# A change to a kernel

A Trainium2 kernel in raw Bass for eight cores. Each change is traced through the code before it is run; then its result is given, and at the end why.

## The inputs

From the reference program:

~~~python
D_MODEL = 4096
BATCH = 4
SEQ = 2048
DEPTH = 1
DEC_BATCH = 128
DEC_SEQ = 4
PAST_LEN = 16384
PAGE_SIZE = 128
N_MEM = 256
D_POOL = 3 * D_MODEL // 8
D_CONV = 3 * D_MODEL // 8
D_XATTN = D_MODEL - D_POOL - D_CONV
N_XHEADS = 4
XHEAD_DIM = D_XATTN // N_XHEADS
POOL_WINDOWS = (2, 4, 8, 16)
N_POOL_GROUPS = len(POOL_WINDOWS)
POOL_GROUP = D_POOL // N_POOL_GROUPS
POOL_STATE = max(POOL_WINDOWS) - 1
CONV_WIDTH = 31
CONV_STATE = CONV_WIDTH - 1
D_IN = 2 * D_POOL + 3 * D_CONV + 2 * D_XATTN
EPS = 1e-6
kernel_name = "pool_conv_memory_hybrid_step"
def setup_inputs(seed: int = 0) -> dict:
    key = jax.random.key(seed)
    ks = jax.random.split(key, 24)
    f32 = jnp.float32
    nrm = lambda k, shape, scale: jax.random.normal(k, shape, f32) * scale
    return {
        "x_prompt": nrm(ks[0], (BATCH, SEQ, D_MODEL), 1.0),
        "mem_prompt": nrm(ks[1], (BATCH, N_MEM, D_MODEL), 1.0),
        "x_sample": nrm(ks[2], (DEC_BATCH, DEC_SEQ, D_MODEL), 1.0),
        "cache_mem_k": nrm(ks[3], (DEPTH, DEC_BATCH, N_MEM, N_XHEADS, XHEAD_DIM), 1.0),
        "cache_mem_v": nrm(ks[4], (DEPTH, DEC_BATCH, N_MEM, N_XHEADS, XHEAD_DIM), 1.0),
        "state_pool": nrm(ks[5], (DEPTH, DEC_BATCH, POOL_STATE, D_POOL), 1.0),
        "state_conv": nrm(ks[6], (DEPTH, DEC_BATCH, CONV_STATE, D_CONV), 0.5),
        "norm_g": 1.0 + nrm(ks[7], (DEPTH, D_MODEL), 0.02),
        "mem_norm_g": 1.0 + nrm(ks[8], (DEPTH, D_MODEL), 0.02),
        "w_in": nrm(ks[9], (DEPTH, D_MODEL, D_IN), D_MODEL ** -0.5),
        "w_mem_k": nrm(ks[10], (DEPTH, D_MODEL, D_XATTN), D_MODEL ** -0.5),
        "w_mem_v": nrm(ks[11], (DEPTH, D_MODEL, D_XATTN), D_MODEL ** -0.5),
        "w_pool": nrm(ks[12], (DEPTH, N_POOL_GROUPS, POOL_GROUP, POOL_GROUP), POOL_GROUP ** -0.5),
        "pool_scale": 1.0 + nrm(ks[13], (DEPTH, D_POOL), 0.02),
        "w_dw": nrm(ks[14], (DEPTH, CONV_WIDTH, D_CONV), CONV_WIDTH ** -0.5),
        "b_dw": nrm(ks[15], (DEPTH, D_CONV), 0.01),
        "conv_ln_g": 1.0 + nrm(ks[16], (DEPTH, D_CONV), 0.02),
        "conv_ln_b": nrm(ks[17], (DEPTH, D_CONV), 0.01),
        "w_pw": nrm(ks[18], (DEPTH, D_CONV, D_CONV), D_CONV ** -0.5),
        "w_out": nrm(ks[19], (DEPTH, D_MODEL, D_MODEL), D_MODEL ** -0.5),
        "final_norm_g": 1.0 + nrm(ks[20], (D_MODEL,), 0.02),
    }
~~~

## The kernel

This version passes the check below. Parts that the changes do not touch are left out, as marked.

~~~python
import contextlib
import collections
import numpy as np
import concourse.bass as bass
import concourse.mybir as mybir
from concourse.bass_utils import run_bass_kernel_spmd
F32 = mybir.dt.float32
BF16 = mybir.dt.bfloat16
AF = mybir.ActivationFunctionType
ALU = mybir.AluOpType
AX = mybir.AxisListType
ENGS = ("pe", "act", "dve", "pool", "sp")
NCORES = 8
D = 4096
NPR = 1024
NH = 32
NS = 64
NT = NPR + NH + NS
W = NPR + NS
EPS = 1e-6
POOLW = (2, 4, 8, 16)
C_G, C_MG, C_PSC, C_BDW, C_LNG, C_LNB, C_WDW, C_INV, C_END = 0, 32, 64, 76, 88, 100, 112, 484, 548
U_U, U_GA, U_V, U_GG, U_GB, U_Q, U_GC = 0, 12, 24, 36, 48, 60, 68
NSLOT = 6
EUW = NH + NPR + 16 * 19
NBLK = 8
# ... lines 27 to 39 left out
class Sched:
# ... lines 41 to 51 left out
    def buf(self, name, spans=(), psum=False):
        b = Buf(name, spans, psum)
        for o in self.bufs:
            if o.psum == psum and any(a < y and x < c for (a, c) in b.spans for (x, y) in o.spans):
                o.alias.append(b)
                b.alias.append(o)
        if b.spans:
            self.bufs.append(b)
        return b
    def _sem(self, key):
        if key not in self.sems:
            self.sems[key] = self.stack.enter_context(self.nc.semaphore("s%d" % self.nsem))
# ... lines 64 to 71 left out
    def deps(self, eng, r, w):
        need = {}
        def add(ev):
            key, val, src = ev
            if src == eng and eng == "pe":
# ... lines 77 to 79 left out
        for b in r:
            for ev in b.w:
                add(ev)
            if b.psum:
                for ev in b.r:
                    if ev[2] != eng:
                        add(ev)
        for b in w:
            for o in [b] + b.alias:
                for ev in o.w:
                    add(ev)
                for ev in o.r:
                    add(ev)
        for key, val in need.items():
            self._wait(eng, key, val)
    def _mark(self, ev, r, w, wa):
# ... lines 96 to 100 left out
        for b in wa:
            b.w = [e for e in b.w if e[0] != ev[0]] + [ev]
    def op(self, eng, fn, r=(), w=(), wa=(), t=0.0):
        self.deps(eng, r, tuple(w) + tuple(wa))
        key = ("eng", eng)
        sem = self._sem(key)
        self.cnt[key] += 1
        fn(self.h[eng]).then_inc(sem, 1)
        self._mark((key, self.cnt[key], eng), r, w, wa)
        self.t[eng] += t
    def dma(self, eng, fn, r=(), w=(), wa=(), sembuf=None):
        self.deps(eng, r, tuple(w) + tuple(wa))
        sb = sembuf or (w[0] if w else r[0])
        if sb.dsem is None:
            self.nbuf += 1
            sb.dsem = ("dma", sb.name, self.nbuf)
        sem = self._sem(sb.dsem)
        self.cnt[sb.dsem] += 16
        fn(self.h[eng]).then_inc(sem, 16)
        self._mark((sb.dsem, self.cnt[sb.dsem], "dma"), r, w, wa)
# ... lines 121 to 125 left out
def build_program(loads_rec=None):
# ... lines 127 to 147 left out
    y_d = dout("y", [W, D])
# ... lines 149 to 154 left out
    with contextlib.ExitStack() as st:
        S = Sched(nc, st)
        ntile = [0]
        def raw(name, off, shape, dt):
# ... lines 159 to 162 left out
            size = n * (4 if dt is F32 else 2)
            assert off % 32 == 0 and BASE + off + size <= TOP, (name, off, size, TOP - BASE)
            return nc.alloc_sbuf_tensor_at("%s_%d" % (name, ntile[0]), [128] + list(shape), dt, offset=BASE + off), size
        def at(name, off, shape, dt):
            t, size = raw(name, off, shape, dt)
            return t, S.buf(name, [(off, off + size)])
        HTS = 32 * NT * 2
        HT, _ = raw("HT", 0, [32, NT], BF16)
        HTb = [S.buf("HT%d" % i, [(kc * NT * 2 + i * 256, kc * NT * 2 + min(NT, i * 128 + 128) * 2) for kc in range(32)])
               for i in range(9)]
# ... lines 173 to 179 stand in the diff
        IDB, IDb = at("IDB", o, [128], BF16)
        o += 256
        ONES, ONb = at("ONES", o, [128], BF16)
        o += 256
        NST, _ = raw("NST", o, [36], F32)
        NSTb = [S.buf("NST%d" % i) for i in range(11)]
        o += 160
        R = o
        R_SS = R + 26112
        R_YB = R + 34816
        R_AT = R + 73984
# ... lines 191 to 196 left out
        SS, SSb = at("SS", R_SS, [W], F32)
        QS, _ = raw("QS", R_SS + 4352, [W], F32)
        QSb = [S.buf("QS%d" % h, [(R_SS + 4352 + 2176 * h, R_SS + 4352 + 2176 * h + 2176)]) for h in range(2)]
        YB = []
        YBb = []
        POS = [9, 10, 11, 3, 4, 5, 6, 7, 8, 0, 1, 2]
        def y_tile(j, p):
            oo = R_YB + 4352 * p
            return (raw("YB", oo, [W], F32)[0],
                    [S.buf("YB%d_0" % j, [(oo, oo + 2048)]), S.buf("YB%d_1" % j, [(oo + 2048, oo + 4096)]),
                     S.buf("YB%d_2" % j, [(oo + 4096, oo + 4352)])])
        for j in range(12):
            t, tb = y_tile(j, j % 9)
            YB.append(t)
            YBb.append(tb)
        YF3 = [y_tile(j, 9 + j) for j in range(3)]
        EU, _ = raw("EU", R_AT, [EUW], F32)
# ... lines 214 to 220 left out
        EA, EAb = [], []
        for i in range(2):
            EA.append(raw("EA", R_EA + 4224 * i, [NH + NPR], F32)[0])
            EAb.append([S.buf("EA%d" % i, [(R_EA + 4224 * i, R_EA + 4224 * i + 4224)])])
        ESA, ESAb = at("ESA", R_EA + 8448, [16, 34], F32)
        SQ, SQb = at("SQ", R_EA + 10624, [544], F32)
        SGS = [at("SGS", R_END + 1024 + 256 * i, [NS], F32) for i in range(2)]
        HM, _ = raw("HM", R_YB + 5 * 4352, [32, 256], BF16)
# ... lines 229 to 233 left out
        for i, oo in enumerate((R_YB + 4352, R_YB + 3 * 4352)):
            XN.append(raw("XN", oo, [D], BF16)[0])
            XNb.append([S.buf("XN%d_%d" % (i, h), [(oo + 4096 * h, oo + 4096 * h + 4096)]) for h in range(2)])
        IDF, IDFb = at("IDF", R_AT, [128], F32)
        q_off = [R_Q + 2176 * c for c in range(5)] + [R_HI, R_LO, R + 78336]
        QA, _ = raw("QA", q_off[0], [5, W], BF16)
        QB, _ = raw("QB", q_off[5], [2, W], BF16)
        QC, _ = raw("QC", q_off[7], [1, W], BF16)
# ... lines 242 to 247 left out
        LNX = [at("LNX", R_SS + 2176 * POS[j], [W], BF16) for j in range(12)]
        CCB = [at("CCB", R + 52224 + 2176 * j, [W], BF16) for j in range(12)]
        c_off = [R + 80512] + q_off[0:7]
        CCC = [at("CCC", c_off[c], [W], BF16) for c in range(8)]
        SGB, SGBb = at("SGB", R + 82688, [W], F32)
        KT, KTb = at("KT", R_EA, [8, 256], BF16)
        PB, PBb = at("PB", R_EA + 4096, [4, 256], BF16)
        OS, OSb = at("OS", R_EA + 6144, [8, NS], F32)
        SM = [at("SM", R_EA + 8192 + 64 * i, [16], F32) for i in range(4)]
# ... lines 257 to 263 stand in the diff
        YT = [at("YT", R + 82688 + 2048 * i, [512], F32) for i in range(2)]
        YT += [at("YT", 65536 + 2048 * i, [512], F32) for i in range(2)]
        JK, JKb = at("JK", 65536 + 4096, [512], BF16)
        SSQ, _ = raw("SSQ", 65536 + 5120, [9, 8], F32)
# ... lines 268 to 274 stand in the diff
        PZ16 = [t.bitcast(BF16) for t in PZ]
        PS16 = [t.bitcast(BF16) for t in PS]
        PZb = [S.buf("pz%d" % i, [(i * 4096, i * 4096 + 4096)], True) for i in range(3)]
        PSb = [S.buf("ps%d" % i, [(12288 + i * 2048, 14336 + i * 2048)], True) for i in range(2)]
        PO = [(PZ[i // 2][:, (i % 2) * 512:(i % 2) * 512 + 512], S.buf("po%d" % i, [(i * 2048, i * 2048 + 2048)], True))
              for i in range(6)]
        PO += [(PS[i][:, :], S.buf("po%d" % (6 + i), [(12288 + i * 2048, 14336 + i * 2048)], True)) for i in range(2)]
# ... lines 282 to 290 left out
        recording = loads_rec is None
# ... lines 292 to 294 left out
        free_slots = collections.deque(range(NSLOT))
        load_slot = {}
        def w_fill():
            if recording:
                return
            while free_slots and wst["issue"] < len(loads):
# ... lines 301 to 303 left out
                s = free_slots.popleft()
                load_slot[k] = s
                n = 1536 if name == "pw" else 2048
                S.dma("pool", lambda e: e.dma_start(out=slots[s][0][:, 0:n], in_=LD[name][i]), w=[slots[s][1]])
        def w_get(name, i):
            k = wst["get"]
            wst["get"] += 1
            if recording:
                rec.append((name, i))
                return k % NSLOT
            assert loads[k] == (name, i) and k in load_slot, (k, loads[k], name, i)
            return load_slot[k]
# ... lines 316 to 323 stand in the diff
        def mm(out, lhsT, rhs, start, stop, r, w):
            n = 1
            for s_ in rhs.shape[1:]:
                n *= s_
            S.op("pe", lambda e: e.matmul(out, lhsT=lhsT, rhs=rhs, start=start, stop=stop), r=r, w=w, t=max(64, n) / 2400 + 0.0025)
        def sync_est(eng):
            S.t[eng] = max(S.t[eng], S.t["pe"])
        def act(out, in_, func, r, w, n, wa=(), **kw):
            S.op("act", lambda e: e.activation(out=out, in_=in_, func=func, **kw), r=r, w=w, wa=wa, t=n / 1200 + 0.25)
# ... lines 333 to 348 stand in the diff
            while bg and S.t["dve"] < until:
                try:
                    next(bg[0][1])
                except StopIteration:
                    done.add(bg[0][0])
                    bg.popleft()
        def bg_need(name):
            while bg and name not in done:
                try:
                    next(bg[0][1])
                except StopIteration:
                    done.add(bg[0][0])
                    bg.popleft()
        S.dma("sp", lambda e: e.dma_start(out=CS[:], in_=cs_d), w=[CSb])
        S.dma("sp", lambda e: e.dma_start(out=IDF[:], in_=id_d), w=[IDFb])
        S.op("dve", lambda e: e.tensor_copy(out=IDB[:], in_=IDF[:]), r=[IDFb], w=[IDb])
        S.op("dve", lambda e: e.memset(ONES[:], 1.0), w=[ONb])
        def norm_load(i, src, rows):
            b = i % 2
            S.dma("sp", lambda e: e.dma_start(out=XT[b][0][0:rows, :], in_=src), w=[XT[b][1]])
        def norm_scale(i, rows):
            b = i % 2
            xt, xtb, xn, xnb, nb = XT[b][0], XT[b][1], XN[b], XNb[b], NSTb[i]
            S.op("act", lambda e: e.activation(out=xn[0:rows, :], in_=xt[0:rows, :], func=AF.Square, accum_out=NST[0:rows, i:i + 1]),
                 r=[xtb], w=[xnb[0], xnb[1], nb])
            S.op("act", lambda e: e.activation(out=NST[0:rows, 12 + i:13 + i], in_=NST[0:rows, i:i + 1], func=AF.Sqrt, scale=1.0 / D, bias=EPS),
                 r=[nb], w=[nb])
            S.op("dve", lambda e: e.reciprocal(out=NST[0:rows, 24 + i:25 + i], in_=NST[0:rows, 12 + i:13 + i]), r=[nb], w=[nb])
            S.op("act", lambda e: e.activation(out=xn[0:rows, 0:2048], in_=xt[0:rows, 0:2048], func=AF.Copy, scale=NST[0:rows, 24 + i:25 + i]),
                 r=[xtb, nb], w=[xnb[0]])
            S.op("dve", lambda e: e.tensor_scalar(out=xn[0:rows, 2048:4096], in0=xt[0:rows, 2048:4096], scalar1=NST[0:rows, 24 + i:25 + i],
                                                  scalar2=None, op0=ALU.mult), r=[xtb, nb], w=[xnb[1]], t=2.2)
        def norm_transpose(i, rows, gcol, dst, dstb, c0, small):
            b = i % 2
            for q in range(4):
                if small:
                    k = ps()
                    t16, tb = PS16[k], PSb[k]
                else:
                    k = pz()
                    t16, tb = PZ16[k], PZb[k]
                tv = t16[:, 0:1024].rearrange("p (k n) -> p k n", k=8)
                for k in range(8):
                    kc = q * 8 + k
                    S.op("pe", lambda e, k=k, kc=kc, tv=tv: e.transpose(out=tv[:, k, 0:rows], in_=XN[b][0:rows, kc * 128:(kc + 1) * 128],
                                                                        identity=IDB[0:rows, 0:rows]), r=[XNb[b][q // 2], IDb], w=[tb], t=0.06)
                S.op("dve", lambda e, q=q, tv=tv: e.tensor_tensor(
                    out=dst[:, q * 8:(q + 1) * 8, c0:c0 + rows], in0=tv[:, :, 0:rows],
                    in1=CS[:, gcol + q * 8:gcol + q * 8 + 8][:, :, None].broadcast_to([128, 8, rows]), op=ALU.mult),
                    r=[tb, CSb], wa=[dstb], t=1.2)
        SEGB = [HTb[0:4], HTb[4:8], HTb[8:9]]
        def seg_ops(sl, half, seg, lo, zi, si, rhsb):
            view = slots[sl][0][:, :].rearrange("p (k n) -> p k n", k=16)
            for k in range(16):
                kc = half * 16 + k
                for sg in seg:
                    if sg < 2:
                        out, a, b, tb = PZ[zi][:, sg * 512:(sg + 1) * 512], sg * 512, sg * 512 + 512, PZb[zi]
                    else:
                        out, a, b, tb = PS[si][:, 0:NT - lo], lo, NT, PSb[si]
                    mm(out, view[:, k, :], HT[:, kc, a:b], kc == 0, kc == 31, [slots[sl][1]] + SEGB[sg], [tb])
        def unit(idx, lo):
            zi, si = pz(), ps()
            for half in range(2):
# ... lines 413 to 419 stand in the diff
            S.dma("sp", lambda e: e.dma_start(out=ESA[:].rearrange("p s r -> p (s r)"), in_=scin_d[j]), w=[ESAb])
        def gg_evac(j, zi, si):
            b = j % 2
            if j >= 2:
                bg_need("conv%d" % (j - 2))
            act(EA[b][:, 0:NH], PS[si][:, 0:NH], AF.Sigmoid, [PSb[si]], [EAb[b][0]], NH)
            act(SGS[b][0][:], PS[si][:, NH:NH + NS], AF.Sigmoid, [PSb[si]], [SGS[b][1]], NS)
            act(EA[b][:, NH:NH + NPR], PZ[zi][:, :], AF.Sigmoid, [PZb[zi]], [], NPR, wa=[EAb[b][0]])
        def v_evac(j, zi, si):
            b = j % 2
            ea = EAb[b][0]
            tt(EA[b][:, 0:NH], PS[si][:, 0:NH], EA[b][:, 0:NH], ALU.mult, [PSb[si], ea], [], NH, wa=[ea])
            tt(ESA[:, :, 30:34], PS[si][:, NH:NH + NS].rearrange("p (s r) -> p s r", s=16),
               SGS[b][0][:].rearrange("p (s r) -> p s r", s=16), ALU.mult, [PSb[si], SGS[b][1]], [ESAb], NS)
            tt(EA[b][:, NH:], PZ[zi][:, :], EA[b][:, NH:], ALU.mult, [PZb[zi], ea], [], NPR, wa=[ea])
            S.dma("sp", lambda e: e.dma_start(out=css_d[j], in_=ESA[:].rearrange("p s r -> p (s r)")), r=[ESAb])
            S.dma("sp", lambda e: e.dma_start(out=csp_d[j], in_=EA[b][:, NH + NPR - 30:NH + NPR]), r=[ea])
            wc = C_WDW + j * 31
            tmp = SQ[:, 0:496].rearrange("p (s k) -> p s k", s=16)
            ys = YB[j][:, NPR:W].rearrange("p (s r) -> p s r", s=16)
            for t_ in range(4):
                tt(tmp, ESA[:, :, t_:t_ + 31], CS[:, wc:wc + 31][:, None, :].broadcast_to([128, 16, 31]), ALU.mult, [ESAb, CSb], [SQb], 496)
                S.op("dve", lambda e, t_=t_: e.tensor_reduce(out=ys[:, :, t_:t_ + 1], in_=tmp, axis=AX.X, op=ALU.add),
                     r=[SQb], w=[YBb[j][2]], t=0.65)
            ts(ys, ys, col(C_BDW + j), None, ALU.add, None, [YBb[j][2], CSb], [YBb[j][2]], NS)
            if j < 11:
                esa_load(j + 1)
            bg.append(("conv%d" % j, conv_gen(j)))
        def sq_half(j, h):
            a, b = h * 544, h * 544 + 544
            act(SQ[:], YB[j][:, a:b], AF.Square, YBb[j], [SQb], 544)
        def sq_add(j, h):
            a, b = h * 544, h * 544 + 544
            if j == 0:
                S.op("dve", lambda e: e.tensor_copy(out=QS[:, a:b], in_=SQ[:]), r=[SQb], w=[QSb[h]], t=0.6)
            else:
                tt(QS[:, a:b], QS[:, a:b], SQ[:], ALU.add, [SQb, QSb[h]], [QSb[h]], 544)
# ... lines 457 to 475 stand in the diff
            else:
                tt(SS[:], SS[:], YB[j][:], ALU.add, YBb[j] + [SSb], [SSb], W)
            yield
            sq_add(j, 0)
            sq_half(j, 1)
            sq_add(j, 1)
            if j < 3:
                S.dma("sp", lambda e: e.dma_start(out=y_d[128 * j:128 * j + 128, 0:W], in_=YB[j][:]), r=YBb[j], w=[spb[j]])
            yield
        spb = [S.buf("sp%d" % j) for j in range(3)]
        def eus_load(j):
            S.dma("sp", lambda e: e.dma_start(out=EU[:, NH + NPR:], in_=spin_d[j]), w=[EUs])
        def u_evac(j, zi, si):
            g = j // 3
            wdt = POOLW[g]
            es = EU[:, NH + NPR:].rearrange("p (s r) -> p s r", s=16)
            acopy(EU[:, 0:NH], PS[si][:, 0:NH], [PSb[si]], [EUp], NH)
            acopy(es[:, :, 15:19], PS[si][:, NH:NH + NS].rearrange("p (s r) -> p s r", s=16), [PSb[si]], [], NS, wa=[EUs])
            acopy(EU[:, NH:NH + NPR], PZ[zi][:, :], [PZb[zi]], [], NPR, wa=[EUp])
            S.dma("sp", lambda e: e.dma_start(out=pss_d[j], in_=EU[:, NH + NPR:]), r=[EUs])
            S.dma("sp", lambda e: e.dma_start(out=psp_d[j], in_=EU[:, NH + NPR - 15:NH + NPR]), r=[EUp])
            sync_est("dve")
            S.t["dve"] += 1.0
            src, srcb = EU, [EUp, EUs]
            for l in range(1, g + 2):
# ... lines 501 to 503 left out
                tt(d_[:, lo:EUW], src[:, lo:EUW], src[:, lo - off:EUW - off], ALU.add, srcb, [db_], EUW)
                src, srcb = d_, [db_]
            pl, plb = PL[j % 3]
            stt(pl[:, 0:NPR], src[:, NH:NH + NPR], 1.0 / wdt, EU[:, NH:NH + NPR], ALU.mult, ALU.subtract, srcb + [EUp], [plb], NPR)
            ic = C_INV + g * 16
            tt(T16[:], src[:, NH:NH + 16], CS[:, ic:ic + 16], ALU.mult, srcb + [CSb], [T16b], 16)
            tt(pl[:, 0:16], T16[:], EU[:, NH:NH + 16], ALU.subtract, [T16b, EUp], [plb], 16)
            stt(pl[:, NPR:W].rearrange("p (s r) -> p s r", s=16), src[:, NH + NPR:].rearrange("p (s r) -> p s r", s=16)[:, :, 15:19],
                1.0 / wdt, es[:, :, 15:19], ALU.mult, ALU.subtract, srcb + [EUs], [plb], NS)
            if j < 11:
                eus_load(j + 1)
        def wp_load(g):
            S.dma("pool", lambda e: e.dma_start(out=WP[:].rearrange("p a b -> p (a b)"), in_=w_pool_d[g]), w=[WPb])
        def ga_evac(j, zi, si):
            act(SGt[:, NPR:W], PS[si][:, 0:NS], AF.Silu, [PSb[si]], [SGtb], NS)
            act(SGt[:, 0:NPR], PZ[zi][:, :], AF.Silu, [PZb[zi]], [], NPR, wa=[SGtb])
        def mix(j):
            g, dj = j // 3, j % 3
            z, s = pz(), ps()
            for cc in range(3):
                for sg, (a, b) in enumerate(((0, 512), (512, 1024), (1024, W))):
                    out, tb = (PZ[z][:, a:b], PZb[z]) if sg < 2 else (PS[s][:, 0:NS], PSb[s])
                    mm(out, WP[:, cc, dj * 128:(dj + 1) * 128], PL[cc][0][:, a:b], cc == 0, cc == 2, [WPb, PL[cc][1]], [tb])
            sync_est("dve")
            stt(CCA[j][0][:, NPR:W], PS[s][:, 0:NS], col(C_PSC + j), SGt[:, NPR:W], ALU.mult, ALU.mult, [PSb[s], SGtb, CSb], [CCA[j][1]], NS)
            stt(CCA[j][0][:, 0:NPR], PZ[z][:, :], col(C_PSC + j), SGt[:, 0:NPR], ALU.mult, ALU.mult, [PZb[z], SGtb, CSb], [CCA[j][1]], NPR)
# ... lines 530 to 532 left out
        def k_unit(c):
            z = pz()
            for half in range(2):
                sl = w_get("mk", 2 * c + half)
                view = slots[sl][0][:, :].rearrange("p (k n) -> p k n", k=16)
                for k in range(16):
                    kc = half * 16 + k
                    mm(PZ[z][:, 0:256], view[:, k, :], HM[:, kc, :], kc == 0, kc == 31, [slots[sl][1]] + HMb, [PZb[z]])
# ... lines 541 to 543 left out
            acopy(kst[:], PZ[z][:, 0:256], [PZb[z]], [kb], 256)
            S.dma("sp", lambda e: e.dma_start(out=mk_d[c], in_=kst[:]), r=[kb], wa=[mkb], sembuf=kb)
        def v_unit(v):
            z = pz()
            for q in range(4):
                sl = w_get("mv", 4 * v + q)
                view = slots[sl][0][:, :].rearrange("p (k n) -> p k n", k=8)
                for k in range(8):
                    kc = q * 8 + k
                    for m in range(2):
                        mm(PZ[z][:, m * 512:m * 512 + 256], HM[:, kc, m * 128:(m + 1) * 128], view[:, k, :], kc == 0, kc == 31,
                           [slots[sl][1], HMb[m]], [PZb[z]])
                w_release(sl)
            for m in range(2):
                kst, kb = KST[nkst[0] % 2]
                nkst[0] += 1
                acopy(kst[:], PZ[z][:, m * 512:m * 512 + 256], [PZb[z]], [kb], 256)
                S.dma("sp", lambda e, m=m, kst=kst: e.dma_start(out=mv_d[m * 128:(m + 1) * 128, v * 256:(v + 1) * 256], in_=kst[:]),
                      r=[kb], wa=[mvb], sembuf=kb)
# ... lines 563 to 589 left out
        def first_seg(u, seg, lo, zi, si):
            for half in range(2):
                seg_ops(fs[2 * u + half], half, (seg,), lo, zi, si, None)
# ... lines 593 to 612 left out
        for s_ in fs[2:4]:
            w_release(s_)
        sync_est("dve")
        v_evac(0, 1, 1)
        first_seg(2, 2, NPR, 2, 0)
        for s_ in fs[4:6]:
            w_release(s_)
        u_evac(0, 2, 0)
# ... lines 621 to 626 stand in the diff
        def flush_mix():
            while pend:
                mix(pend.pop(0))
        def run_unit(kind, i):
            if TRACE:
                print("%8.1f dve %8.1f bg %d  %s %d" % (S.t["pe"], S.t["dve"], len(bg), kind, i))
            if kind == "u":
                flush_mix()
                u_evac(i, *unit(U_U + i, NPR))
            elif kind == "ga":
                z = unit(U_GA + i, NPR + NH)
                flush_mix()
                ga_evac(i, *z)
                pend.append(i)
            elif kind == "k":
                k_unit(i)
            elif kind == "v":
                v_unit(i)
            elif kind == "gg":
                gg_evac(i, *unit(U_GG + i, NPR))
                flush_mix()
            elif kind == "q":
                q_unit(i)
            elif kind == "vv":
                z = unit(U_V + i, NPR)
                flush_mix()
                v_evac(i, *z)
        def q_unit(c):
            zi, si = unit(U_Q + c, NPR + NH)
            acopy(Qt[c][:, NPR:W], PS[si][:, 0:NS], [PSb[si]], [Qb[c][8]], NS)
            acopy(Qt[c][:, 0:NPR], PZ[zi][:, :], [PZb[zi]], Qb[c][0:8], NPR)
# ... lines 658 to 662 left out
        def stats():
            zz = []
            for src, sbs in ((SS, [SSb]), (QS, QSb)):
                z, s = pz(), ps()
                zz.append((z, s))
                acopy(HI[:], src[:], sbs, [HIb], W)
                tt(LO[:], src[:], HI[:], ALU.subtract, sbs + [HIb], [LOb], W)
                for part, pb in ((HI, HIb), (LO, LOb)):
                    for sg, (a, b) in enumerate(((0, 512), (512, 1024), (1024, W))):
                        out, tb = (PZ[z][:, a:b], PZb[z]) if sg < 2 else (PS[s][:, 0:NS], PSb[s])
                        mm(out, ONES[:], part[:, a:b], part is HI, part is LO, [ONb, pb], [tb])
            (z, s), (z2, s2) = zz
            ts(MU[:, NPR:W], PS[s][:, 0:NS], 1.0 / 1536, None, ALU.mult, None, [PSb[s]], [MUb], NS)
            ts(MU[:, 0:NPR], PZ[z][:, :], 1.0 / 1536, None, ALU.mult, None, [PZb[z]], [], NPR, wa=[MUb])
            tt(RS[:], MU[:], MU[:], ALU.mult, [MUb], [RSb], W)
            stt(RS[:, NPR:W], PS[s2][:, 0:NS], 1.0 / 1536, RS[:, NPR:W], ALU.mult, ALU.subtract, [PSb[s2], RSb], [RSb], NS)
            stt(RS[:, 0:NPR], PZ[z2][:, :], 1.0 / 1536, RS[:, 0:NPR], ALU.mult, ALU.subtract, [PZb[z2], RSb], [RSb], NPR)
        def ln_gen(js, first):
            if first:
                act(RS[:], RS[:], AF.Sqrt, [RSb], [RSb], W, scale=1.0, bias=EPS)
                S.op("dve", lambda e: e.reciprocal(out=RS[:], in_=RS[:]), r=[RSb], w=[RSb], t=7.0)
                yield
            for j in js:
                y, yb = YF3[j] if j < 3 else (YB[j], YBb[j])
                tt(y[:], y[:], MU[:], ALU.subtract, yb + [MUb], yb, W)
                tt(y[:], y[:], RS[:], ALU.mult, yb + [RSb], yb, W)
                act(LNX[j][0][:], y[:], AF.Silu, yb + [CSb], [LNX[j][1]], W, scale=col(C_LNG + j), bias=col(C_LNB + j))
                yield
        al = collections.deque(a_units[1:])
        kl = collections.deque(kv_units)
        ql = collections.deque(range(8))
        j = 1
        ready = None
# ... lines 696 to 702 stand in the diff
                bg.append(("ln0", ln_gen((9, 10, 11, 3, 4, 5, 6, 7, 8), True)))
            if j < 12 and idle(j) and not (j == 5 and kl):
                pair(j)
                j += 1
            elif kl:
                for _ in range(2):
                    if kl:
                        run_unit(*kl.popleft())
                if al:
                    run_unit(*al.popleft())
            elif al:
                run_unit(*al.popleft())
            else:
                if not back:
                    back = True
                    flush_mix()
                    for i in range(3):
                        S.dma("sp", lambda e, i=i: e.dma_start(out=YF3[i][0][:], in_=y_d[128 * i:128 * i + 128, 0:W]), r=[spb[i]], w=YF3[i][1])
                    bg.append(("ln1", ln_gen((0, 1, 2), False)))
                if j < 12:
                    bg_need("conv%d" % (j - 2))
                    continue
                if ql[0] == 7:
                    bg_need("ln1")
                run_unit("q", ql.popleft())
        assert ready == 1e9
        bg_need("ln1")
        S.dma("pool", lambda e: e.dma_start(out=KT[:], in_=mk_d.rearrange("c p m -> p c m")), r=[mkb], w=[KTb])
        def softmax(z, k):
            sm, smb = SM[k % 4]
            tv = PZ[z][:, :].rearrange("p (h n) -> p h n", h=4)
            S.op("dve", lambda e: e.tensor_reduce(out=sm[:, 0:4], in_=tv, axis=AX.X, op=ALU.max), r=[PZb[z]], w=[smb], t=1.2)
            ts(sm[:, 4:8], sm[:, 0:4], -1.0 / 16, None, ALU.mult, None, [smb], [smb], 4)
            for h in range(4):
                act(tv[:, h, :], tv[:, h, :], AF.Exp, [PZb[z], smb], [], 256, wa=[PZb[z], smb], scale=1.0 / 16, bias=sm[:, 4 + h:5 + h],
                    accum_out=sm[:, 8 + h:9 + h])
            S.op("dve", lambda e: e.reciprocal(out=sm[:, 12:16], in_=sm[:, 8:12]), r=[smb], w=[smb], t=0.1)
            tt(PB[:], tv, sm[:, 12:16][:, :, None].broadcast_to([128, 4, 256]), ALU.mult, [PZb[z], smb], [PBb], 1024)
        def p_transpose():
            z = pz()
            tv = PZ16[z][:, 0:1024].rearrange("p (k n) -> p k n", k=8)
            for h in range(4):
                for mc in range(2):
                    S.op("pe", lambda e, h=h, mc=mc: e.transpose(out=tv[:, 2 * h + mc, :], in_=PB[:, h, mc * 128:(mc + 1) * 128],
                                                                 identity=IDB[:]), r=[PBb, IDb], w=[PZb[z]], t=0.06)
            return tv, PZb[z]
        def qk_prompt(ti):
            z = pz()
            for h in range(4):
                for ec in range(2):
                    c = 2 * h + ec
                    mm(PZ[z][:, h * 256:(h + 1) * 256], Qt[c][:, ti * 128:(ti + 1) * 128], KT[:, c, :], ec == 0, ec == 1,
                       [Qb[c][ti], KTb], [PZb[z]])
            softmax(z, ti)
        def tr_prompt(ti):
            tv, tb = p_transpose()
            a, b = ti * 128, ti * 128 + 128
            acopy(QA[:, :, a:b], tv[:, 0:5, :], [tb], [Qb[c][ti] for c in range(5)], 640)
            acopy(QB[:, :, a:b], tv[:, 5:7, :], [tb], [Qb[c][ti] for c in (5, 6)], 256)
            acopy(QC[:, :, a:b], tv[:, 7:8, :], [tb], [Qb[7][ti]], 128)
        def qk_sample(q):
            z = pz()
            for jj in range(4):
# ... lines 766 to 769 left out
                for h in range(4):
                    for ec in range(2):
                        c = 2 * h + ec
                        mm(PZ[z][32 * jj:32 * jj + 32, h * 256:(h + 1) * 256], Qt[c][:, w0:w0 + 32], view[:, c, :], ec == 0, ec == 1,
                           [Qb[c][8], slots[sl][1]], [PZb[z]])
                w_release(sl)
            softmax(z, 8 + q)
        def tr_sample(q):
            tv, tb = p_transpose()
            o_ = 0 if q < 2 else 28
            sv = tv.rearrange("p k (j r) -> p k j r", r=32)[:, :, :, o_:o_ + 4]
            dv = PTS[:, :, 16 * q:16 * q + 16].rearrange("p k (j t) -> p k j t", t=4)
            for k in range(8):
                acopy(dv[:, k], sv[:, k], [tb], [PTSb], 16)
        def pv_sample(q):
            z = pz()
            for jj in range(4):
# ... lines 787 to 789 left out
                for c in range(8):
                    for mc in range(2):
                        mm(PZ[z][:, c * 16 + 4 * jj:c * 16 + 4 * jj + 4], view[:, mc, c * 128:(c + 1) * 128],
                           PTS[:, 2 * (c // 2) + mc, 4 * s_:4 * s_ + 4], mc == 0, mc == 1, [slots[sl][1], PTSb], [PZb[z]])
                w_release(sl)
            acopy(OS[:, :, 16 * q:16 * q + 16], PZ[z][:, 0:128].rearrange("p (c t) -> p c t", c=8), [PZb[z]], [OSb], 128)
        steps = [(qk_sample, tr_sample, q) for q in range(4)] + [(qk_prompt, tr_prompt, ti) for ti in range(8)]
        for j in range(12):
# ... lines 798 to 805 stand in the diff
            for kc in range(12):
                for sg, (a, b) in enumerate(((0, 512), (512, 1024), (1024, W))):
                    out, tb = (PZ[z][:, a:b], PZb[z]) if sg < 2 else (PS[s][:, 0:NS], PSb[s])
                    mm(out, view[:, kc, :], LNX[kc][0][:, a:b], kc == 0, kc == 11, [slots[sl][1], LNX[kc][1]], [tb])
            w_release(sl)
            tt(CCB[j][0][:, NPR:W], PS[s][:, 0:NS], SGB[:, NPR:W], ALU.mult, [PSb[s], SGBb], [CCB[j][1]], NS)
# ... lines 812 to 834 stand in the diff
                    mm(PZ[z][:, sg * 512:(sg + 1) * 512], VB[:, mc, c * 128:(c + 1) * 128], Qt[2 * h + mc][:, sg * 512:(sg + 1) * 512],
# ... lines 836 to 844 stand in the diff
        ydb = [S.buf("y%d" % i) for i in range(9)]
        order = [(blk, ti) for blk in range(NBLK - NLAST) for ti in range(9)]
        order += [(blk, ti) for ti in range(9) for blk in range(NBLK - NLAST, NBLK)]
        nxr = [0]
        def xr_load():
            n = nxr[0]
            if n >= len(order):
                return
            nxr[0] += 1
            blk, ti = order[n]
            t0, x0, rows = OT[ti]
            S.dma("sp", lambda e: e.dma_start(out=XR[n % 4][0][0:rows, :], in_=x_d[x0:x0 + rows, blk * 512:(blk + 1) * 512]), w=[XR[n % 4][1]])
        for _ in range(3):
# ... lines 858 to 869 stand in the diff
            if blk == 1 and ti == 0:
# ... lines 871 to 884 stand in the diff
                 r=[yb], w=[JKb], wa=[SSQb[ti]])
# ... lines 886 to 908 stand in the diff
    f = lambda a: np.ascontiguousarray(np.asarray(a, dtype=np.float32))
    xp, xs, mem = f(inp["x_prompt"]), f(inp["x_sample"]), f(inp["mem_prompt"])
    ck = f(inp["cache_mem_k"])[0].reshape(128, 256, 8, 128).transpose(0, 3, 2, 1)
    ck = np.ascontiguousarray(ck).reshape(128, 128, 2048)
    cv = f(inp["cache_mem_v"])[0].reshape(128, 2, 128, 1024).transpose(0, 2, 1, 3)
    cv = np.ascontiguousarray(cv).reshape(128, 128, 2048)
    sp = np.zeros((128, 1536, 19), np.float32)
    sp[:, :, 0:15] = f(inp["state_pool"])[0].transpose(0, 2, 1)
# ... lines 917 to 934 left out
    cbase[:, C_BDW:C_BDW + 12] = f(inp["b_dw"])[0].reshape(12, 128).T
# ... lines 936 to 939 left out
    for c in range(NCORES):
# ... lines 941 to 944 left out
        if s0 > 0:
            x[NPR:NPR + NH] = xp[b, s0 - NH:s0]
        x[NPR + NH:NT] = xs[16 * c:16 * c + 16].reshape(NS, D)
# ... lines 948 to 951 left out
        spc = sp[16 * c:16 * c + 16].reshape(16, 12, 128, 19).transpose(1, 2, 0, 3)
# ... lines 953 to 957 left out
        in_maps.append(m)
    return in_maps
_NC_CACHE = {}
def kernel(**inputs):
    in_maps = _host_inputs(inputs)
    if "nc" not in _NC_CACHE:
        _, rec = build_program()
# ... lines 965 to 967 left out
    R = res.results
# ... lines 969 to 991 left out
~~~

## The check

Each version is built for the chip and then run in the instruction-level simulator with its race detector on. The run must end, and the outputs must be finite and agree with the reference within bounds. A version can fail by a data race, a semaphore race, a deadlock, NaN or inf, wrong values, a read of memory that it has not written, or a refusal by the build. The simulator fills memory that was never written with NaN and refuses most reads of bytes that still belong to an earlier tile.

## Change 1, to the kernel above

~~~diff
--- before.py
+++ after.py
@@ -173,7 +173,6 @@
         o = HTS
         slot_o = o
         slots = [at("slot", o + 4096 * i, [2048], BF16) for i in range(NSLOT)]
-        ACC, ACCb = at("ACC", o + 4096 * (NSLOT - 1), [NPR], F32)
         o += 4096 * NSLOT
         CS, CSb = at("CS", o, [C_END], F32)
         o += 2208
@@ -257,7 +256,7 @@
         PTS, PTSb = at("PTS", R + 97920, [8, NS], BF16)
         VB, VBb = at("VB", R_SS, [2, 1024], BF16)
         SGC = [at("SGC", R_SS + 4096 + 4352 * i, [W], F32) for i in range(2)]
-        WO = [at("wo", R_SS + 12800, [8, 512], BF16)]
+        WO = [at("wo", R_SS + 16384, [8, 512], BF16)]
         WO += [at("wo", slot_o + 8192 * i, [8, 512], BF16) for i in range(3)]
         WO += [at("wo", 8192 * i, [8, 512], BF16) for i in (4, 5, 6, 7, 0, 1, 2, 3)]
         XR = [at("XR", R_EA + 2048 * i, [512], F32) for i in range(4)]
@@ -268,7 +267,7 @@
         SSQb = [S.buf("SSQ%d" % i, [(65536 + 5120 + 32 * i, 65536 + 5152 + 32 * i)]) for i in range(9)]
         R2, _ = raw("R2", 65536 + 5440, [32], F32)
         R2b = [S.buf("R2%d" % i, [(65536 + 5440, 65536 + 5568)]) if i == 0 else S.buf("R2%d" % i) for i in range(9)]
-        YF = [at("YF", R_SS + 12288 * i, [3072], F32) for i in range(2)]
+        YF = [at("YF", R_SS + 4096 * i, [1024], F32) for i in range(6)]
         FG, FGb = at("FG", slot_o, [D], F32)
         PZ = [st.enter_context(nc.psum_tensor("pz%d" % i, [128, 1024], F32)) for i in range(3)]
         PS = [st.enter_context(nc.psum_tensor("ps%d" % i, [128, 512], F32)) for i in range(2)]
@@ -316,8 +315,7 @@
         def w_release(s):
             if recording:
                 return
-            if s < NSLOT - 1:
-                free_slots.append(s)
+            free_slots.append(s)
             w_fill()
         def col(c):
             return CS[:, c:c + 1]
@@ -333,16 +331,16 @@
         def acopy(out, in_, r, w, n, wa=()):
             S.op("act", lambda e: e.copy(out=out, in_=in_), r=r, w=w, wa=wa, t=n / 1200 + 0.2)
         def tt(out, a, b, op, r, w, n, wa=()):
-            S.op("dve", lambda e: e.tensor_tensor(out=out, in0=a, in1=b, op=op), r=r, w=w, wa=wa, t=n / 960 + 0.09)
+            S.op("dve", lambda e: e.tensor_tensor(out=out, in0=a, in1=b, op=op), r=r, w=w, wa=wa, t=n / 960 + 0.13)
         def ts(out, a, s1, s2, op0, op1, r, w, n, wa=()):
             if s2 is None:
-                S.op("dve", lambda e: e.tensor_scalar(out=out, in0=a, scalar1=s1, scalar2=None, op0=op0), r=r, w=w, wa=wa, t=n / 960 + 0.09)
+                S.op("dve", lambda e: e.tensor_scalar(out=out, in0=a, scalar1=s1, scalar2=None, op0=op0), r=r, w=w, wa=wa, t=n / 960 + 0.13)
             else:
                 S.op("dve", lambda e: e.tensor_scalar(out=out, in0=a, scalar1=s1, scalar2=s2, op0=op0, op1=op1), r=r, w=w, wa=wa,
-                     t=n / 960 + 0.09)
+                     t=n / 960 + 0.13)
         def stt(out, a, s, b, op0, op1, r, w, n, wa=()):
             S.op("dve", lambda e: e.scalar_tensor_tensor(out=out, in0=a, scalar=s, in1=b, op0=op0, op1=op1), r=r, w=w, wa=wa,
-                 t=n / 960 + 0.09)
+                 t=n / 960 + 0.13)
         bg = collections.deque()
         done = set()
         def bg_run(until):
@@ -413,7 +411,7 @@
                 sl = w_get("in", 2 * idx + half)
                 seg_ops(sl, half, (0, 1, 2), lo, zi, si, None)
                 w_release(sl)
-            bg_run(S.t["pe"])
+            bg_run(S.t["pe"] - 2.0)
             sync_est("dve")
             return zi, si
         def esa_load(j):
@@ -457,19 +455,15 @@
         def conv_gen(j):
             b = j % 2
             wc = C_WDW + j * 31
-            ya, yab = YB[j][:, 0:NPR], YBb[j][0:2]
             for k in range(31):
-                i_ = EA[b][:, 2 + k:2 + k + NPR]
-                o_, ob = (ya, yab) if k % 2 == 0 else (ACC[:], [ACCb])
-                if k == 0:
-                    ts(o_, i_, col(wc), col(C_BDW + j), ALU.mult, ALU.add, [EAb[b][0], CSb], ob, 800)
-                elif k == 1:
-                    ts(o_, i_, col(wc + k), None, ALU.mult, None, [EAb[b][0], CSb], ob, 800)
-                else:
-                    stt(o_, i_, col(wc + k), o_, ALU.mult, ALU.add, [EAb[b][0], CSb] + ob, ob, NPR)
+                for h in range(2):
+                    o_ = YB[j][:, h * 512:(h + 1) * 512]
+                    i_ = EA[b][:, 2 + k + h * 512:2 + k + h * 512 + 512]
+                    if k == 0:
+                        ts(o_, i_, col(wc), col(C_BDW + j), ALU.mult, ALU.add, [EAb[b][0], CSb], [YBb[j][h]], 400)
+                    else:
+                        stt(o_, i_, col(wc + k), o_, ALU.mult, ALU.add, [EAb[b][0], CSb, YBb[j][h]], [YBb[j][h]], 512)
                 yield
-            tt(ya, ya, ACC[:], ALU.add, yab + [ACCb], yab, NPR)
-            yield
             sq_half(j, 0)
             if j == 0:
                 S.op("dve", lambda e: e.tensor_copy(out=SS[:], in_=YB[j][:]), r=YBb[j], w=[SSb], t=0.8)
@@ -621,6 +615,7 @@
         rot["ps"] = 1
         tile_T(9)
         tile_T(10)
+        S.t["dve"] = S.t["pe"]
         a_units = [(k, 3 * g + i) for g in range(4) for k in ("u", "ga") for i in range(3)]
         kv_units = [("k", c) for c in range(8)] + [("v", v) for v in range(4)]
         pend = []
@@ -696,7 +691,7 @@
         back = False
         while j < 12 or al or kl or ql:
             if ready is None and "conv11" in done:
-                ready = S.t["dve"] + 12
+                ready = S.t["dve"] + 8
             if ready is not None and S.t["pe"] >= ready:
                 ready = 1e9
                 stats()
@@ -798,8 +793,8 @@
             zi, si = unit(U_GB + j, NPR + NH)
             act(SGB[:, NPR:W], PS[si][:, 0:NS], AF.Silu, [PSb[si]], [SGBb], NS)
             act(SGB[:, 0:NPR], PZ[zi][:, :], AF.Silu, [PZb[zi]], [], NPR, wa=[SGBb])
-            qk, tr, n = steps[j]
-            qk(n)
+            if j > 0:
+                steps[j - 1][1](steps[j - 1][2])
             sl = w_get("pw", j)
             view = slots[sl][0][:, 0:1536].rearrange("p (k n) -> p k n", k=12)
             z, s = pz(), ps()
@@ -812,23 +807,24 @@
             tt(CCB[j][0][:, 0:NPR], PZ[z][:, :], SGB[:, 0:NPR], ALU.mult, [PZb[z], SGBb], [CCB[j][1]], NPR)
             if 4 <= j < 8:
                 pv_sample(j - 4)
-            tr(n)
+            steps[j][0](steps[j][2])
         S.dma("pool", lambda e: e.dma_start(out=VB[:], in_=mv_d.rearrange("(m q) c -> q m c", q=128)), r=[mvb], w=[VBb])
-        wo_n = [0]
-        wo_list = [WO[0], WO[1], WO[2], WO[3]] + [WO[4 + (k - 4) % 8] for k in range(4, 32)]
+        wo_list = []
+        wo_free = collections.deque(WO)
         def wo_load():
-            k = wo_n[0]
-            if k >= 32:
+            k = len(wo_list)
+            if k >= 32 or not wo_free:
                 return
-            wo_n[0] += 1
-            t, tb = wo_list[k]
+            t, tb = wo_free.popleft()
+            wo_list.append((t, tb))
             S.dma("pool", lambda e: e.dma_start(out=t[:].rearrange("p k n -> p (k n)"), in_=w_out_d[k]), w=[tb])
-        for c in range(8):
+        def wo_release(k):
+            if k not in (1, 2) and (wo_list[k] is not WO[0] or len(wo_list) < 20):
+                wo_free.append(wo_list[k])
+                wo_load()
+        def pv_prompt(c):
             b = c % 2
             h = c // 2
-            zi, si = unit(U_GC + c, NPR + NH)
-            act(SGC[b][0][:, NPR:W], PS[si][:, 0:NS], AF.Silu, [PSb[si]], [SGC[b][1]], NS)
-            act(SGC[b][0][:, 0:NPR], PZ[zi][:, :], AF.Silu, [PZb[zi]], [], NPR, wa=[SGC[b][1]])
             z = pz()
             for mc in range(2):
                 for sg in range(2):
@@ -836,9 +832,19 @@
                        mc == 0, mc == 1, [VBb] + Qb[2 * h + mc][4 * sg:4 * sg + 4], [PZb[z]])
             tt(CCC[c][0][:, NPR:W], OS[:, c, :], SGC[b][0][:, NPR:W], ALU.mult, [OSb, SGC[b][1]], [CCC[c][1]], NS)
             tt(CCC[c][0][:, 0:NPR], PZ[z][:, :], SGC[b][0][:, 0:NPR], ALU.mult, [PZb[z], SGC[b][1]], [CCC[c][1]], NPR)
+        for c in range(8):
+            b = c % 2
+            zi, si = unit(U_GC + c, NPR + NH)
+            act(SGC[b][0][:, NPR:W], PS[si][:, 0:NS], AF.Silu, [PSb[si]], [SGC[b][1]], NS)
+            act(SGC[b][0][:, 0:NPR], PZ[zi][:, :], AF.Silu, [PZb[zi]], [], NPR, wa=[SGC[b][1]])
+            if c == 0:
+                steps[11][1](steps[11][2])
+                continue
+            for c_ in ((0, 1) if c == 1 else (c,)):
+                pv_prompt(c_)
             if c == 6:
                 wo_load()
-        for _ in range(7):
+        for _ in range(11):
             wo_load()
         CC = CCA + CCB + CCC
         OT = [(128 * i, 128 * i, 128) for i in range(8)] + [(NPR, NPR + NH, NS)]
@@ -858,12 +864,14 @@
             xr_load()
         nyf = [0]
         def yf_load():
-            ti = nyf[0]
-            if ti >= 9:
+            m = nyf[0]
+            if m >= 27:
                 return
             nyf[0] += 1
+            ti, p = m // 3, m % 3
             t0, x0, rows = OT[ti]
-            S.dma("sp", lambda e: e.dma_start(out=YF[ti % 2][0][0:rows, :], in_=y_d[t0:t0 + rows, 0:3072]), r=[ydb[ti]], w=[YF[ti % 2][1]])
+            S.dma("sp", lambda e: e.dma_start(out=YF[m % 6][0][0:rows, :], in_=y_d[t0:t0 + rows, p * 1024:(p + 1) * 1024]),
+                  r=[ydb[ti]], w=[YF[m % 6][1]])
         for n, (blk, ti) in enumerate(order):
             t0, x0, rows = OT[ti]
             last = blk >= NBLK - NLAST
@@ -871,14 +879,16 @@
                 S.dma("sp", lambda e: e.dma_start(out=FG[:], in_=fg_d), w=[FGb])
             xr_load()
             if n == (NBLK - NLAST) * 9:
-                yf_load()
-                yf_load()
+                for _ in range(6):
+                    yf_load()
             o_, ob = PO[n % 8]
             for q in range(4):
                 t, tb = wo_list[4 * blk + q]
                 for k in range(8):
                     kc = 8 * q + k
                     mm(o_[0:rows, :], CC[kc][0][:, t0:t0 + rows], t[:, k, :], kc == 0, kc == 31, [tb, CC[kc][1]], [ob])
+                if not last and ti == 8:
+                    wo_release(4 * blk + q)
             yt, yb = YT[n % 4]
             tt(yt[0:rows, :], o_[0:rows, :], XR[n % 4][0][0:rows, :], ALU.add, [ob, XR[n % 4][1]], [yb], 512)
             S.op("act", lambda e: e.activation(out=JK[0:rows, :], in_=yt[0:rows, :], func=AF.Square, accum_out=SSQ[0:rows, ti, blk:blk + 1]),
@@ -886,23 +896,36 @@
             if not last:
                 S.dma("sp", lambda e: e.dma_start(out=y_d[t0:t0 + rows, blk * 512:(blk + 1) * 512], in_=yt[0:rows, :]),
                       r=[yb], wa=[ydb[ti]], sembuf=yb)
-                if ti == 8:
-                    for _ in range(4):
-                        wo_load()
-            elif blk == NBLK - 1:
-                f, fb = YF[ti % 2]
+            elif blk < NBLK - 1:
+                for p in range(3):
+                    f, fb = YF[(3 * ti + p) % 6]
+                    tt(f[0:rows, :], f[0:rows, :], FG[0:rows, p * 1024:(p + 1) * 1024], ALU.mult, [fb, FGb], [fb], 1024)
+                tt(yt[0:rows, :], yt[0:rows, :], FG[0:rows, 3072:3584], ALU.mult, [yb, FGb], [yb], 512)
+            else:
                 rb = R2b[ti]
                 S.op("dve", lambda e: e.tensor_reduce(out=R2[0:rows, ti:ti + 1], in_=SSQ[0:rows, ti, :], axis=AX.X, op=ALU.add),
                      r=[SSQb[ti]], w=[rb])
                 S.op("act", lambda e: e.activation(out=R2[0:rows, 10 + ti:11 + ti], in_=R2[0:rows, ti:ti + 1], func=AF.Sqrt, scale=1.0 / D, bias=EPS),
                      r=[rb], w=[rb])
                 S.op("dve", lambda e: e.reciprocal(out=R2[0:rows, 20 + ti:21 + ti], in_=R2[0:rows, 10 + ti:11 + ti]), r=[rb], w=[rb])
-                for (src, sb_, c0, c1) in ((f, fb, 0, 3072), (YT[(n - 1) % 4][0], YT[(n - 1) % 4][1], 3072, 3584), (yt, yb, 3584, 4096)):
-                    stt(src[0:rows, 0:c1 - c0], src[0:rows, 0:c1 - c0], R2[0:rows, 20 + ti:21 + ti], FG[0:rows, c0:c1], ALU.mult, ALU.mult,
-                        [sb_, rb, FGb], [sb_], c1 - c0)
-                    S.dma("sp", lambda e, src=src, c0=c0, c1=c1: e.dma_start(out=y_d[t0:t0 + rows, c0:c1], in_=src[0:rows, 0:c1 - c0]),
-                          r=[sb_], sembuf=sb_)
-                yf_load()
+                rs = R2[0:rows, 20 + ti:21 + ti]
+                def put(src, sb_, c0, c1):
+                    S.dma("sp", lambda e: e.dma_start(out=y_d[t0:t0 + rows, c0:c1], in_=src[0:rows, 0:c1 - c0]), r=[sb_], sembuf=sb_)
+                pieces = [YF[(3 * ti + p) % 6] for p in range(3)]
+                f, fb = pieces[2]
+                S.op("act", lambda e: e.activation(out=f[0:rows, :], in_=f[0:rows, :], func=AF.Copy, scale=rs), r=[fb, rb], w=[fb])
+                y6, y6b = YT[(n - 1) % 4]
+                S.op("act", lambda e: e.activation(out=y6[0:rows, :], in_=y6[0:rows, :], func=AF.Copy, scale=rs), r=[y6b, rb], w=[y6b])
+                for p in range(2):
+                    g, gb = pieces[p]
+                    ts(g[0:rows, :], g[0:rows, :], rs, None, ALU.mult, None, [gb, rb], [gb], 1024)
+                    put(g, gb, p * 1024, (p + 1) * 1024)
+                put(f, fb, 2048, 3072)
+                stt(yt[0:rows, :], yt[0:rows, :], rs, FG[0:rows, 3584:4096], ALU.mult, ALU.mult, [yb, rb, FGb], [yb], 512)
+                put(y6, y6b, 3072, 3584)
+                put(yt, yb, 3584, 4096)
+                for _ in range(3):
+                    yf_load()
         S.finish()
     return nc, rec
 def _host_inputs(inp):
~~~

### Trace

1. Hunks in order.
- ACC (slot 5's bytes) is removed.
- WO[0] moves from R_SS+12800 to R_SS+16384.
- YF becomes six 4096-byte pieces instead of two of 12288.
- `w_release` frees every slot.
- The DVE estimate overhead goes from 0.09 to 0.13.
- `bg_run` stops at `S.t["pe"] - 2.0`.
- `conv_gen` works per 512-column half, with one accumulator.
- `S.t["dve"] = S.t["pe"]` is set before the main loop; `ready` is dve + 8.
- In the pw loop each transpose comes one trip after its qk; the last is in the GC loop.
- `wo_list` is built dynamically, with `wo_release`; `pv_prompt` is split out.
- `yf_load` has 27 pieces; the final scaling is split between ACT and DVE.

2. Space. R_SS = R+26112. WO[0] is R+42496..50688, YF ends at R+50688, and CCB starts at R+52224. SGC ends at R_SS+12800, below WO[0]. LNX overlaps WO[0], but its last read is the pw loop at j=11, traced before the load at c==6. `S.buf` records aliases and `deps` waits on them, so this closes.

3. Deadlock in general: `deps` waits only on events already traced, and each queue is emitted in trace order. Every wait points backwards, so reordering blocks cannot form a cycle.

4. Slot 5: ACC's users are gone with the tile. `w_get` order is recorded by a first build with the same estimates; `w_fill` pops free slots in the same order. Lines 301-303 are left out, but the release/refill pair is symmetric for all six slots.

5. conv halves: h=0 writes bytes 0..2048, h=1 2048..4096, matching the spans of `YBb[j][0]` and `[1]`. At k=30, h=1 the read is columns 544..1056 of EA, whose width is NH+NPR = 1056. In bounds. The k==0 `ts` writes before any `stt` reads. `sq_half(j, 0)` reads 0..544 with all three buffers named. Closed.

6. Softmax skew: PB is written by `steps[j][0]` and read at j+1 by `steps[j - 1][1]` before the next softmax. `pv_sample(0)` at j=4 follows `tr_sample(3)`, also at j=4. `tr_prompt(7)` runs at c==0, `pv_prompt(0)` at c==1. SGC[0] is still intact then; c==2 rewrites it later. CCC[1] overwrites Qt[0] only after the matmuls of heads 0 and 1 have read it. Closed.

7. WO rotation. `wo_list.append((t, tb))` makes a new tuple, so `wo_list[k] is not WO[0]` is always true. Does WO[0] then collide with YF[4] and YF[5]? Twelve loads first fill WO[0..11]. Block 0 releases k=0 (k=12 goes into WO[0]) and k=3 (13 into WO[3]). Block 1 brings 14..17, block 2 18..21. In block 3, k=12 is WO[0] and is released, so k=22 goes there. Blocks 3 to 5 load 22..31. k=22 is read in block 5, and the YF loads at n=54 are traced after it and wait on the alias. The dead guard is harmless. FG covers WO[1] and WO[2], which k in (1, 2) never returns.

8. Finale: at blk 6 each YF piece is multiplied by FG, at blk 7 by `rs`. `y6` is YT[(n-1)%4], scaled by FG the trip before. YF[m%6] is reloaded after its store; `ydb` orders the reads of y. Scale APs on ACT are legal [rows,1] operands, as the Trainium skill's ScalarE page allows. Closed.

9. The scheduling loop depends on estimates. When `al` and `kl` are empty, the else branch appends ln1 to `bg`. ln0 is appended only with `stats()`, which needs conv11 done and pe >= ready. `bg` is FIFO. Can ln1 run before `stats()` writes MU and RS?

10. PE time until `al` and `kl` empty:
- 22 gg/vv units at 32 x (2 x 0.2158 + 0.0425) = 15.2: 334.
- 11 u units: 167.
- 12 ga units at 14.75: 177.
- 12 mixes at 1.38: 17.
- 8 k units at 3.5 and 4 v units at 7: 56.
The total is about 751.

11. DVE work in the old code: a conv costs about 36.5 plus 2.5 for the sums, and `v_evac` about 6.7. Over 12, less the first `v_evac`, that is about 541. u evacuations add 71 and mixes 16, for 628. Capacity is 751 less about 17 lost where `mix` calls `sync_est`: 734. conv11 ends some 100 before the lists run out, so `stats()` precedes ln1.

12. The new code: a tap step is 2 x (0.533 + 0.13) = 1.327, so a conv is about 40.9 plus 2.65 and `v_evac` 6.94, or about 599 in all. With u (73) and mix (17) the sum is about 689. In addition, `bg_run` stops up to 2.0 short and `sync_est("dve")` then lifts dve to pe, discarding the rest. A 15.18 unit takes 10 steps (13.27) and drops 1.9; a 14.75 unit drops 1.5. Over 45 units that is 60 to 75. Capacity is 734 - 65, about 670, below the 689 needed. The reduction of 12 to 8 recovers only 4.

13. Consequence if the deficit holds: with j at 12, `bg` is [conv11, ln1]. A q unit's `bg_run` finishes conv11 and may go on into ln1 in the same call. Even if it stops, the next unit's `bg_run` comes before the loop head tests pe against `ready` again. If j is below 12, ln1 stands ahead of a later conv, which is no better. ln1 executes `tt(y[:], y[:], MU[:], ALU.subtract, ...)`, while MU is written only in `stats()`. `deps` finds no writer event of MU under that name and adds no wait, so bytes never written, or another tile's, are read. `bg_need("ln1")` would then also return without draining ln0.

14. Limits: `idle`, `pair`, and MU's address are in left-out lines. The estimate's deficit is 20 to 30 out of 750, so a few unseen details could reverse it. The memory and ordering edits themselves close.

15. Forecast: the layout, WO rotation and finale hold up. The one open danger is the estimator, whose margin of about 100 has turned slightly negative. ln1 then reads MU before `stats()` has written it, a read of unwritten or foreign bytes that the simulator refuses. This ranks first, though it is likely rather than certain.

Verdict before the run: it reads memory that it has not written, or goes out of bounds (chance of passing: 45 in 100).

### Result

The version read memory that it had not written, or went out of bounds.

~~~text
RuntimeError: Attempt to read data for sbuf tensor MU_67_109 (id: 72) accessed memory that's potentially conflicting with
  - EA_50_92 (line 165, 
~~~

## Trying a fix

Step 13 found this: `MU_67_109` in the message is the MU that ln1 subtracts; with `stats()` not yet traced, its bytes still belong to `EA_50_92`. The repair must place conv11 and `stats()` before ln1, and before q units, because Qt[5] and Qt[6] start at R_HI and R_LO.

~~~diff
--- before.py
+++ after.py
@@ -709,4 +709,12 @@
                 run_unit(*al.popleft())
             else:
+                if j < 12:
+                    bg_need("conv%d" % (j - 2))
+                    continue
+                if ready != 1e9:
+                    flush_mix()
+                    bg_need("conv11")
+                    ready = S.t["pe"]
+                    continue
                 if not back:
                     back = True
@@ -715,7 +723,4 @@
                         S.dma("sp", lambda e, i=i: e.dma_start(out=YF3[i][0][:], in_=y_d[128 * i:128 * i + 128, 0:W]), r=[spb[i]], w=YF3[i][1])
                     bg.append(("ln1", ln_gen((0, 1, 2), False)))
-                if j < 12:
-                    bg_need("conv%d" % (j - 2))
-                    continue
                 if ql[0] == 7:
                     bg_need("ln1")
~~~

With the lists empty and j at 12, the branch drains conv11, sets ready to the PE estimate and returns to the loop head, which traces `stats()` and queues ln0. Only then are ln1 and the q units reached, whatever the estimates say. No tile moves and every wait still points backwards. The left-out `idle` and addresses, and faults in the later rewritten phases that this one hid, are the remaining risk. Chance of passing: 82 in 100.

The patched version passed the check.

The run confirms that the reordered branch clears the read of MU; the patched version was not run on a chip. The patch cures the fault but adds order: "before q units" is more than the cause supports, since Qt[0] to Qt[4] lie outside R_HI and R_LO, and that HI and LO lie there is a guess at left-out lines. Every q unit, 0 to 4 included, is now traced after conv11 and `stats()`. Gating only ln1's append would order ln1 but leave q units free to be traced before `stats()`. Neither hunk was run alone.

## Why change 1 failed

The deciding rule comes from `deps`: for reads of an SBUF buffer it looks at `b.w` alone, so a reader traced before its first writer gets no wait. The append of ln1 never asked whether `stats()` had been traced. Before the change, the earlier estimated completion of the convs likely protected it. A chip would be harmed too: the emitted program subtracts bytes that are not the mean.

The trace in hindsight. Steps 9 and 13 decided it; steps 10 to 12 gave the arithmetic. One statement in the layout part is false: step 6 says CCC[1] overwrites Qt[0] "only after the matmuls of heads 0 and 1 have read it"; `h = c // 2` makes both `pv_prompt(0)` and `pv_prompt(1)` head 0. Its conclusion stands, as head 0 is the reader of Qt[0].

The first result settles the doubt of step 14 about the thin margin: ln1 did come before `stats()`. The loss of 17 for `mix` in step 11 and the total of 60 to 75 in step 12 were estimates, resting partly on the left-out `idle` and `pair`. The total in step 12 also does not follow from its own drops: 33 units at 1.9 and 12 at 1.5 make about 81, which only widens the deficit. The patched version's pass bears out the memory and ordering edits that the trace had closed, within what the check tests.

To carry over. When a change alters the time estimates that steer trace order, check each generator appended to a background queue for a buffer whose writer is traced only under a separate time condition; here ln1 needed `stats()` first.
